# A change to a kernel

A Trainium2 kernel in raw Bass. Each change is traced through the code before it is run; then its result is given, and at the end why.

## The inputs

From the reference program:

~~~python
D_MODEL = 1024
BATCH = 1
SEQ = 256
DEPTH = 2
DEC_BATCH = 8
DEC_SEQ = 8
PAST_LEN = 1024
PAGE_SIZE = 128
N_MIXERS = 2
N_GDN_LAYERS = (DEPTH + 1) // 2
N_NSA_LAYERS = DEPTH // 2
RMS_EPS = 1e-6
GDN_QK_HEADS = 8
GDN_V_HEADS = 16
GDN_DK = 128
GDN_DV = 128
GDN_QK_DIM = GDN_QK_HEADS * GDN_DK
GDN_V_DIM = GDN_V_HEADS * GDN_DV
GDN_CONV_CH = 2 * GDN_QK_DIM + GDN_V_DIM
GDN_CONV_W = 4
GDN_CHUNK = 64
GDN_PROJ = GDN_CONV_CH + GDN_V_DIM + 2 * GDN_V_HEADS
NSA_HEADS = 16
NSA_KV_GROUPS = 4
NSA_GROUP_SIZE = NSA_HEADS // NSA_KV_GROUPS
NSA_DH = 64
NSA_Q_DIM = NSA_HEADS * NSA_DH
NSA_KV_DIM = NSA_KV_GROUPS * NSA_DH
NSA_N_KV = 6
NSA_N_GATES = 3
NSA_PROJ = NSA_Q_DIM + NSA_N_KV * NSA_KV_DIM + NSA_N_GATES * NSA_HEADS
CMP_STRIDE = 16
CMP_LEN = 2 * CMP_STRIDE
CMP_HIDDEN = 256
SEL_BLOCK = 64
SEL_TOPN = 8
WINDOW = 512
NSA_Q_BLOCK = 64
NEG_INF = -1e30
FORCE_SCORE = 1e9
D_FF = 2816
FFN_CONV_W = 3
kernel_name = "hybrid_gdn_nsa_convffn_step"
~~~

The reference program's inputs, by name, type and shape:

~~~text
x_prompt: float32 [1, 256, 1024]
x_sample: float32 [8, 8, 1024]
cache_nsa_kv: float32 [1, 80, 128, 4, 4, 64]
cache_nsa_win: float32 [1, 8, 512, 2, 4, 64]
state_gdn_s: float32 [1, 8, 16, 128, 128]
state_gdn_conv: float32 [1, 8, 3, 4096]
state_ffn_conv: float32 [2, 8, 2, 2816]
page_table: int32 [8, 8]
gdn_norm: float32 [1, 1024]
gdn_w_in: float32 [1, 1024, 6176]
gdn_conv_w: float32 [1, 4, 4096]
gdn_a_log: float32 [1, 16]
gdn_dt_bias: float32 [1, 16]
gdn_out_norm: float32 [1, 128]
gdn_w_out: float32 [1, 2048, 1024]
nsa_norm: float32 [1, 1024]
nsa_w_in: float32 [1, 1024, 2608]
nsa_cmp_pe: float32 [1, 2, 32, 64]
nsa_cmp_w1: float32 [1, 2, 32, 64, 256]
nsa_cmp_w2: float32 [1, 2, 256, 64]
nsa_w_out: float32 [1, 1024, 1024]
ffn_norm: float32 [2, 1024]
ffn_w_up: float32 [2, 1024, 5632]
ffn_conv_w: float32 [2, 3, 2816]
ffn_w_down: float32 [2, 2816, 1024]
final_norm: float32 [1024]
~~~

## The kernel

This version passes the check below. Parts that the changes do not touch are left out, as marked.

~~~python
from contextlib import ExitStack
import numpy as np
import concourse.bass as bass
from concourse import mybir
ALU = mybir.AluOpType
ACT = mybir.ActivationFunctionType
F32 = mybir.dt.float32
F32R = mybir.dt.float32r
I32 = mybir.dt.int32
AX = mybir.AxisListType
P = 128
D = 1024
KD = D // P
TP, NB, TQ = 256, 8, 8
TS = NB * TQ
T = TP + TS
EPS = 1e-6
QKH, VH, DK = 8, 16, 128
CONV_CH = (2 * QKH + VH) * DK
V_DIM = VH * DK
NCT = CONV_CH // P
# ... lines 22 to 59 left out
def split_count(name):
    return sum(SPLITS[name])
def constants():
    parts, where, at = [], {}, 0
    def put(name, a):
# ... lines 65 to 68 left out
        parts.append(full)
# ... lines 70 to 75 left out
    pad = lambda a: np.concatenate([a, np.zeros((P - a.shape[0], a.shape[1]))])
    put("ident", eye)
    put("ones", np.ones((P, P)))
    causal3 = np.concatenate([up, up, pad(up[:64, :64] * same8)], 1)
    eye3 = np.concatenate([eye, eye, pad(eye[:64, :64])], 1)
# ... lines 81 to 86 left out
    for k in range(3):
        m = low[k] * 1.0
        put(f"level{k}", np.concatenate([m, m, pad(m[:64, :64])], 1))
# ... lines 90 to 92 left out
    put("level0T", np.concatenate([m, m, pad(m[:64, :64])], 1))
# ... lines 94 to 130 left out
    return np.concatenate(parts, 1), where, base
class Steps:
    def __init__(self, sem, order, loop, lag):
        self.sem, self.order, self.at, self.first = sem, order, 0, len(order) if lag else 1 if loop else 0
        self.index = {name: n for n, name in enumerate(order)}
        assert len(self.index) == len(order)
    def step(self, name):
        assert self.order[self.at] == name, (name, self.order[self.at])
        self.at = (self.at + 1) % len(self.order)
        return 1
    def count(self, name, it=0):
        return it * len(self.order) + self.index[name] + 1 + self.first
    def all_before(self, it, extra=0):
        return it * len(self.order) + extra + self.first
class Space:
    def __init__(self, low, high, cut, size):
        self.low, self.high, self.cut, self.size, self.at = low, high, cut, size, 0
    def take(self, *dims, parts=P, off=None):
        n = int(np.prod(dims))
        if off is None:
            off = self.at
            self.at += n
        assert off + n <= self.size and (off >= self.cut or off + n <= self.cut), (off, n)
        ap = self.high[0:parts, off - self.cut:off - self.cut + n] if off >= self.cut else self.low[0:parts, off:off + n]
        return shaped(ap, dims)
def shaped(ap, dims):
    if len(dims) > 1:
        names = "abcd"[:len(dims)]
        ap = ap.rearrange(f"p ({' '.join(names)}) -> p {' '.join(names)}", **dict(zip(names, dims)))
# ... lines 160 to 162 left out
def build(nc, ins, outs, where, base_cols):
    ctx = ExitStack()
    with ctx:
        def sem(name):
            return ctx.enter_context(nc.semaphore(name))
        def steps(name, order, loop=False, lag=False):
            return Steps(sem(name), order, loop, lag)
        size, cut = 53072, 22840
        sbuf_low = ctx.enter_context(nc.sbuf_tensor("sbuf_resident", [P, cut], F32))
        sbuf_high = ctx.enter_context(nc.sbuf_tensor("sbuf_stages", [P, size - cut], F32))
        sbuf_at = nc._sbuf_addr_for_side(None) - 4 * size
        pages_sb = ctx.enter_context(nc.sbuf_tensor("page_rows", [1, 2 * NB * NPG], I32))
        psum = ctx.enter_context(nc.psum_tensor("psum", [P, 8, 512], F32))
        space = Space(sbuf_low, sbuf_high, cut, size)
# ... lines 177 to 183 left out
        def const(name, parts=P):
            at, n = where[name]
            return tables[0:parts, at:at + n]
        ident, ones = const("ident"), const("ones")
# ... lines 188 to 192 left out
        a_log = space.take(1, parts=VH)
        dt_bias = space.take(1, parts=VH)
# ... lines 195 to 209 left out
        eps_col = space.take(1)
# ... lines 211 to 235 left out
        space.at = phase
        x_tok = space.take(3, D)
        norm_rows = space.take(D, parts=5)
        g_rows = space.take(CONV_CH, parts=NB * GP + GW)
        f_rows = [space.take(FF, parts=NB * FP + FW) for _ in range(2)]
        e_rows = space.take(P, parts=32)
# ... lines 242 to 258 left out
        S1 = dict(pe=steps("turned", [f"g{n}" for n in range(NTURN)]),
                  dve=steps("turned_copied_dve", [f"g{n}" for n in range(0, NTURN, 2)]),
                  act=steps("turned_copied_act", [f"g{n}" for n in range(1, NTURN, 2)]))
        def pe_turns(pe):
            pe.wait_ge(const_in, 16)
            for n, (_, dst, items, rows) in enumerate(turns):
# ... lines 265 to 270 left out
                for src, r, col in items:
                    last = pe.transpose(psum[:, n % 8, col:col + r], src, ident[0:r, 0:r])
# ... lines 273 to 285 left out
        def dve_prepare(dve):
            dve.memset(eps_col, EPS)
# ... lines 288 to 292 left out
        def norm_stage(name, which, low=None, low_rounded=None, units=None):
            steps_of = dict(act=steps(f"{name}_act", ["square", "root"]),
                            pe=steps(f"{name}_pe", ["sum"]),
                            dve=steps(f"{name}_dve", ["inverse"] + [f"scaled{k}" for k in range(KD)]))
            pe_steps, act_steps, dve_steps = steps_of["pe"], steps_of["act"], steps_of["dve"]
            def act(eng):
# ... lines 299 to 301 left out
                eng.wait_ge(pe_steps.sem, pe_steps.count("sum"))
                eng.activation(rinv, psum[:, 0, 0:T], ACT.Sqrt, bias=eps_col, scale=1.0 / D).then_inc(act_steps.sem, act_steps.step("root"))
# ... lines 304 to 307 left out
            def pe(eng):
# ... lines 309 to 311 left out
                last.then_inc(pe_steps.sem, pe_steps.step("sum"))
            def dve(eng):
                for u in range(2 if low else 0):
                    low_part(eng, units, u, KD * 2)
                eng.wait_ge(act_steps.sem, act_steps.count("root"))
                eng.reciprocal(rinv, rinv).then_inc(dve_steps.sem, dve_steps.step("inverse"))
# ... lines 318 to 326 left out
            return dict(pe=pe, act=act, dve=dve)
# ... lines 328 to 443 left out
        space.at = phase
        qkv = space.take(NCT, T)
        z = space.take(VH, T)
        core = space.at
        conv_rows = space.take(CONV_CH, parts=NB * GP + GP)
        BT = 8
        NTILE = 2 * (NCT // 2)
        S3 = dict(tap=steps("gdn_first_tap", [f"tap{j}" for j in range(NTILE)]),
                  silu=steps("gdn_silu", [f"silu{j}" for j in range(NTILE)]),
                  conv=steps("gdn_conv", [x for j in range(NTILE) for x in conv_steps(f"{j}", GP)]))
# ... lines 454 to 459 left out
        def pe_gdn_in(pe):
# ... lines 461 to 464 left out
            with pe.Fori(0, NQ) as i:
                for j in range(4):
# ... lines 467 to 470 left out
                    for x in (2 * j, 2 * j + 1):
                        last = pe.transpose(psum[0:27, 4 + x // 4, (x % 4) * P:(x % 4 + 1) * P], tails[:, x, :], ident)
# ... lines 473 to 482 left out
        def act_gdn_in(act):
            act.sem_inc(rows_copied, 1)
            def silu(j):
                act.wait_ge(S3["conv"].sem, S3["conv"].count(conv_steps(f"{j}", GP)[-1]))
                silu_of_conv(act, qkv[:, j, :], conv_y[j % 2], GP).then_inc(S3["silu"].sem, S3["silu"].step(f"silu{j}"))
# ... lines 488 to 519 left out
                    act.dma_start(outs["gdn_conv_prompt"].rearrange("l b w c -> (l b w) c"), conv_rows[0:GP, :]).then_inc(conv_rows_stored, 16)
                    act.dma_start(outs["gdn_conv_sample"].rearrange("l b w c -> (l b w) c"), conv_rows[GP:27, :]).then_inc(conv_rows_stored, 16)
        def pool_gdn_in(pool):
            pool.wait_ge(ab_split, 1)
            pool.tensor_tensor(w_ab_lo, w_ab, w_ab_hi, ALU.subtract).then_inc(ab_split, 1)
            for j in range(NCT):
                u, l = j // 2, j % 2
                if j >= 2:
                    pool.wait_ge(S3["conv"].sem, S3["conv"].count(conv_steps(f"{j - 2}", GP)[-1]))
                put_history(pool, xpg[l], gconv[:, j, 0:NB * GP].rearrange("p (b c) -> p b c", b=NB), GP).then_inc(history_put, 1)
                pool.wait_ge(lane_free[l], read_count("gdn_in", 0, u, l))
                keep_tail(pool, xpg[l], tails[:, j % 8, :], GP).then_inc(tail_kept, 1)
            pool.wait_ge(conv_rows_stored, 32)
        def dve_gdn_in(dve):
            for j in range(NCT):
                u, l = j // 2, j % 2
                dve.wait_ge(S3["tap"].sem, S3["tap"].count(f"tap{j}"))
                later_taps(dve, S3["conv"], f"{j}", xpg[l], conv_y[l], lambda n: gconv[:, j, NB * GP + n:NB * GP + n + 1], GP)
                if l == 0:
                    low_part(dve, "gdn_in", u + 2, KD * 2)
            for u in range(NCT // 2 + 2, 24):
                low_part(dve, "gdn_in", u, KD * 2)
        space.at = core
        rows4 = space.take(4, T, parts=VH)
        gtok = space.take(3, 4, VH)
        scratch = space.at
        gx = [space.take(T, parts=VH) for _ in range(4)]
        ea = space.take(1, parts=VH)
# ... lines 548 to 557 stand in the diff
            act.wait_ge(small_in, 16 * 4)
            act.activation(gx[0], psum[0:VH, 7, 0:T], ACT.Exp, scale=-1.0).then_inc(act_steps.sem, act_steps.step("nbexp"))
            def squares(g):
# ... lines 561 to 582 stand in the diff
            dve.wait_ge(ab_done, 1)
            dve.wait_ge(small_in, 16 * 4)
            dve.tensor_scalar(gx[1], psum[0:VH, 6, 0:T], dt_bias, None, ALU.add).then_inc(dve_steps.sem, dve_steps.step("dt"))
            dve.wait_ge(dve_steps.sem, dve_steps.count("dt"))
            dve.tensor_scalar(gx[3], gx[1], 0.0, None, ALU.max).then_inc(dve_steps.sem, dve_steps.step("relu"))
            dve.wait_ge(act_steps.sem, act_steps.count("nbexp"))
# ... lines 589 to 594 stand in the diff
            dve.tensor_scalar(gx[3], gx[3], ea, -1.0, ALU.mult, ALU.mult).then_inc(dve_steps.sem, dve_steps.step("g"))
            dve.wait_ge(dve_steps.sem, dve_steps.count("g"))
            dve.tensor_tensor_scan(rows4[:, C_G, :], const("carry", VH), gx[3], 0.0, ALU.mult, ALU.add).then_inc(dve_steps.sem, dve_steps.step("scan"))
            dve.wait_ge(dve_steps.sem, dve_steps.count("scan"))
            g = rows4[:, C_G, :]
            dve.tensor_tensor(gx[3][:, 0:TP].rearrange("p (a b) -> p a b", a=2),
                                     g[:, P - 1:TP:P].unsqueeze(2).to_broadcast([VH, 2, P]),
# ... lines 602 to 625 stand in the diff
                    j = 4 * g + x
                    last = pe.matmul(psum[0:VH, 4, 0:T], pick_cols[:, VH - 1 - j:2 * VH - 1 - j], sq[g % 2][:, x, :], start=(j == 0), stop=(j == VH - 1))
                last.then_inc(S4["pe"].sem, S4["pe"].step(f"sum{g}"))
            def spread(j):
                if j >= 4:
                    pe.wait_ge(dve_steps.sem, dve_steps.count(f"out{j - 4}"))
# ... lines 632 to 647 stand in the diff
        kS = space.take(W3)
        qS = space.take(T)
        hd = []
        for _ in range(2):
            start = space.at
            h = dict(X=space.take(T), v=space.take(W3), at=space.take(W3), bts=space.take(W3), egc=space.take(T),
                     qkd=space.take(T), qd=space.take(T), kdec=space.take(3, P), S=space.take(2, P), S0=space.take(NB, P))
            h["spread"] = space.take(NB, P, off=start)
            h["rows"] = space.take(2, T, parts=VH, off=space.at)
            h["R"], h["vn"] = space.take(3, P), space.take(3, P)
            hd.append(h)
        ktok = space.take(3, P)
        kqmask = kmask_space.rearrange("p (b x c) -> p b x c", b=NB, x=2)
        for h in hd:
            h["P"] = h["bts"]
            h["Y"] = space.take(W3)
            h["dec"] = h["Y"][:, 0:T]
        row_src = [h["rows"] for h in hd]
        o_heads = qkv[:, 2 * QKH:, :]
        LEVELS = 7
        width = lambda k: T if k < 3 else TP
        both = lambda names: [f"{x}{h}" for x in names for h in range(2)]
        S5 = dict(
            pe=steps("core_pe", ["gram0", "ktok", "gram"] + both(["rows"]) + both(["at"])
                     + [f"{x}{k}{h}" for k in range(1, LEVELS) for x in "pxy" for h in range(2) if not (x == "x" and k == LEVELS - 1)]
                     + both(["vtok", "ks", "v0", "s1", "ks1", "v1", "s2", "o"]) + both(["snew"]), lag=True),
            dve=steps("core_dve", both(["row", "bts", "d", "cd", "at1", "at2", "qkd", "qd", "ya", "yb", "xa", "xb"])
                      + [f"{x}{k}{h}" for k in range(1, LEVELS) for x in "pxy" for h in range(2) if not (x == "x" and k == LEVELS - 1)]
                      + both(["rs", "vn0", "vns", "s1", "r1", "vn1", "s2"]) + both(["snew"]), lag=True),
            act=steps("core_act", ["k", "q"] + both(["v"]) + ["ktok"] + both(["egc", "dec", "kdec", "r"]) + both(["qs"]) + both(["o"]), loop=True),
            pool=steps("core_pool", ["kmask", "s0g0", "s0g1", "spread0", "spread1"], lag=True))
# ... lines 679 to 685 left out
        TURNED = 3
        turned = [space.take(4 * P, off=at + x * 4 * P) for x in range(TURNED)]
# ... lines 688 to 694 left out
        cv_stage = space.take(2, KV_DIM, off=gconv_at + 2 * NC2, parts=NCMP)
# ... lines 696 to 702 left out
        C = dict(
            pe=steps("cmp_pe", ["t0", "t1", "u0"] + [x for m in range(2, 8) for x in (f"t{m}", f"u{m - 1}")] + ["h0", "u7", "o"], lag=True),
            act=steps("cmp_act", [f"c{m}" for m in range(8)] + ["h0", "h1", "s"], loop=True))
# ... lines 706 to 752 left out
        def turn_rows(pe, u, m):
# ... lines 754 to 756 left out
            for j in range(4):
                c0 = (j % 2) * P
                last = pe.transpose(psum[:, T_BANK, j * P:(j + 1) * P], raw[m // 4][:, 2 * (m % 4) + j // 2, c0:c0 + P], ident)
            last.then_inc(C["pe"].sem, C["pe"].step(f"t{m}"))
        def hidden_part(pe, u, v, m, t):
            if t == 0:
                pe.wait_ge(C["act"].sem, C["act"].count(f"c{m}", u))
            for half in range(2):
                blocks = turned[m % TURNED].rearrange("p (x n) -> p x n", x=8)[:, :, half:half + NCMP]
# ... lines 766 to 787 left out
        def copy_turned_rows(act, u, m):
            act.wait_ge(C["pe"].sem, C["pe"].count(f"t{m}", u))
            act.wait_ge(C["pe"].sem, C["pe"].count(f"u{m - 3}", u) if m >= 3 else C["pe"].count(f"u{(6, 7, 5)[m]}", u - 1))
            for s2 in range(2):
                for g2 in range(2):
                    src = psum[64 * g2:64 * g2 + DH, T_BANK, 256 * s2:256 * (s2 + 1)].rearrange("p (a b) -> p a b", a=2)
                    dst = turned[m % TURNED][64 * s2:64 * s2 + DH].rearrange("p (a g b) -> p a g b", a=2, g=2)[:, :, g2, :]
                    last = act.copy(dst, src)
            last.then_inc(C["act"].sem, C["act"].step(f"c{m}"))
        def hidden_silu(act, u, v, t):
            act.wait_ge(C["pe"].sem, C["pe"].count("h0" if t == 0 else "u7", u))
            act.wait_ge(C["pe"].sem, C["pe"].count("o", u - 1))
            act.activation(cmp_hid[t], psum[:, H_BANK[t], 0:4 * NC2], ACT.Silu, bias=pe_bias[:, 2 * v + t:2 * v + t + 1]).then_inc(C["act"].sem, C["act"].step(f"h{t}"))
# ... lines 801 to 812 left out
        def pe_core(pe):
# ... lines 814 to 817 left out
            with pe.Fori(0, QKH // 2) as g:
                for v in range(2):
                    pe_core_pair(pe, 2 * g + v, v)
        def pe_core_pair(pe, i, v):
# ... lines 822 to 830 left out
            for u in range(3):
                last = pe.transpose(psum[:, B_BANK[1], u * P:(u + 1) * P], kS[:, u * P:(u + 1) * P], ident)
# ... lines 833 to 847 left out
            for h in range(2):
                pe.wait_ge(dve_steps.sem, dve_steps.count(f"at2{h}", i))
                for u in range(3):
                    last = pe.transpose(psum[:, B_BANK[h], u * P:(u + 1) * P], hd[h]["at"][:, u * P:(u + 1) * P], ident)
# ... lines 852 to 883 left out
            for h in range(2):
                pe.wait_ge(dve_steps.sem, dve_steps.count(f"p{LEVELS - 1}{h}", i))
                for u in range(3):
                    last = pe.transpose(psum[:, A_BANK[h], u * P:(u + 1) * P], hd[h]["v"][:, u * P:(u + 1) * P], ident)
# ... lines 888 to 916 left out
                pe.matmul(psum[:, B_BANK[h], P:2 * P], kS[:, P:2 * P], d["S"][:, 0, :], start=True, stop=True).then_inc(pe_steps.sem, pe_steps.step(f"ks1{h}"))
# ... lines 918 to 936 left out
            for h in range(2):
                d = hd[h]
                pe.wait_ge(pool_steps.sem, pool_steps.count(f"spread{h}", i))
                pe.wait_ge(act_steps.sem, act_steps.count(f"o{h}", i))
                pe.wait_ge(dve_steps.sem, dve_steps.count(f"s2{h}", i))
                for x, b in ((0, A_BANK[h]), (1, B_BANK[h])):
                    last = pe.matmul(psum[:, b, :], d["kdec"][0:TS, 2, :],
                                     d["spread"][0:TS, 4 * x:4 * x + 4, :].rearrange("p a b -> p (a b)"), start=True, stop=True)
                last.then_inc(pe_steps.sem, pe_steps.step(f"snew{h}"))
            compressed_rows(pe, i, v)
        def act_core(act):
# ... lines 948 to 955 left out
            with act.Fori(0, QKH // 2) as g:
                for v in range(2):
                    act_core_pair(act, g, 2 * g + v, v)
        def act_core_pair(act, g, i, v):
# ... lines 960 to 962 left out
            act.copy(kS[:, 0:T], one(qkv[:, bass.ds(QKH + i, 1), :])).then_inc(act_steps.sem, act_steps.step("k"))
            act.copy(qS, one(qkv[:, bass.ds(i, 1), :])).then_inc(act_steps.sem, act_steps.step("q"))
            act.wait_ge(S5["pool"].sem, S5["pool"].count("spread1", i - 1))
            act.wait_ge(pe_steps.sem, pe_steps.all_before(i))
            for h in range(2):
                act.copy(hd[h]["v"][:, 0:T], one(qkv[:, bass.ds(2 * QKH + 2 * i + h, 1), :])).then_inc(act_steps.sem, act_steps.step(f"v{h}"))
# ... lines 969 to 980 left out
            for h in range(2):
                for u in range(3):
                    last = act.activation(hd[h]["kdec"][:, u, :], ktok[:, u, :], ACT.Copy, scale=gtok[:, u, C_E, bass.ds(2 * i + h, 1)])
# ... lines 984 to 986 left out
            for h in range(2):
                act.wait_ge(pe_steps.sem, pe_steps.count(f"vtok{h}", i))
                for u in range(3):
                    r = P if u < 2 else TS
                    last = act.activation(hd[h]["R"][0:r, u, :], psum[0:r, A_BANK[h], u * P:(u + 1) * P], ACT.Copy,
                                          scale=gtok[0:r, u, C_B, bass.ds(2 * i + h, 1)])
                last.then_inc(act_steps.sem, act_steps.step(f"r{h}"))
            for h in range(2):
                act.wait_ge(pe_steps.sem, pe_steps.count(f"ks{h}", i))
                act.activation(hd[h]["vn"][TS:P, 2, :], psum[TS:P, B_BANK[h], 3 * P:4 * P], ACT.Copy,
                               scale=gtok[TS:P, 2, C_N, bass.ds(2 * i + h, 1)]).then_inc(act_steps.sem, act_steps.step(f"qs{h}"))
# ... lines 998 to 1005 left out
        def dve_core(dve):
# ... lines 1007 to 1013 left out
            for h in hd:
                dve.tensor_copy(h["qkd"][TS:P, TP:T], ident[TS:P, TS:P]).then_inc(pads, 1)
            col = lambda parts, u, c, i, h: gtok[0:parts, u, c, bass.ds(2 * i + h, 1)]
            with dve.Fori(0, QKH) as i:
                for h in range(2):
                    dve.wait_ge(pe_steps.sem, pe_steps.all_before(i))
                    dve.tensor_scalar(row_src[h], rows4[:, 0:2, :], ident[0:VH, bass.ds(2 * i + h, 1)], None, ALU.mult).then_inc(dve_steps.sem, dve_steps.step(f"row{h}"))
# ... lines 1021 to 1059 left out
                for k in range(1, LEVELS):
                    n = width(k)
                    for h in range(2):
                        dve.wait_ge(pe_steps.sem, pe_steps.count(f"p{k}{h}", i))
                        if k < 3:
                            dve.tensor_tensor(hd[h]["P"][:, 0:n], psum[:, A_BANK[h], 0:n], const(f"level{k}"), ALU.mult).then_inc(dve_steps.sem, dve_steps.step(f"p{k}{h}"))
                        else:
                            pair = lambda ap: ap.rearrange("p (a b) -> p a b", a=2)
                            dve.tensor_tensor(pair(hd[h]["P"][:, 0:n]), pair(psum[:, A_BANK[h], 0:n]),
                                                     const(f"level{k}").unsqueeze(1).to_broadcast([P, 2, P]), ALU.mult).then_inc(dve_steps.sem, dve_steps.step(f"p{k}{h}"))
# ... lines 1070 to 1075 left out
                for h in range(2):
                    dve.wait_ge(pe_steps.sem, pe_steps.count(f"ks{h}", i))
                    dve.wait_ge(act_steps.sem, act_steps.count(f"r{h}", i))
                    dve.scalar_tensor_tensor(out=hd[h]["R"][0:TS, 2, :], in0=psum[0:TS, B_BANK[h], 3 * P:4 * P], scalar=col(TS, 2, C_N, i, h),
# ... lines 1080 to 1087 left out
                    dve.tensor_copy(hd[h]["S"][:, 0, :], psum[:, B_BANK[h], 0:P]).then_inc(dve_steps.sem, dve_steps.step(f"s1{h}"))
                for h in range(2):
                    dve.wait_ge(pe_steps.sem, pe_steps.count(f"ks1{h}", i))
                    dve.scalar_tensor_tensor(out=hd[h]["R"][:, 1, :], in0=psum[:, B_BANK[h], P:2 * P], scalar=col(P, 1, C_N, i, h),
# ... lines 1092 to 1099 left out
                    dve.scalar_tensor_tensor(out=hd[h]["S"][:, 1, :], in0=hd[h]["S"][:, 0, :], scalar=hd[h]["egc"][:, TP - 1:TP],
                                                    in1=psum[:, B_BANK[h], 3 * P:4 * P], op0=ALU.mult, op1=ALU.add).then_inc(dve_steps.sem, dve_steps.step(f"s2{h}"))
# ... lines 1102 to 1106 left out
        def pool_core(pool):
            pool.sem_inc(S5["pool"].sem, S5["pool"].first)
            with pool.Fori(0, QKH // 2) as g:
                for v in range(2):
                    pool_core_pair(pool, g, 2 * g + v, v)
            pool.wait_ge(state_out, STATES * QKH + 16)
            for v in range(2):
                pool.wait_ge(cmp_out[v], 8 * UNITS_CMP + 16)
        def pool_core_pair(pool, g, i, v):
# ... lines 1116 to 1121 left out
            for x, src in ((0, kS), (1, qS)):
                last = pool.tensor_tensor(kqmask[:, :, x, :], const("col_seq").rearrange("p (b c) -> p b c", b=NB),
                                          src[:, TP:T].unsqueeze(1).to_broadcast([P, NB, TS]), ALU.mult)
            last.then_inc(pool_steps.sem, pool_steps.step("kmask"))
            for h in range(2):
                pool.wait_ge(pe_steps.sem, pe_steps.count(f"ks{h}", i))
                pool.tensor_tensor(hd[h]["S0"], hd[h]["S0"],
                                   hd[h]["egc"][:, TP + TQ - 1:T:TQ].unsqueeze(2).to_broadcast([P, NB, P]), ALU.mult).then_inc(pool_steps.sem, pool_steps.step(f"s0g{h}"))
            for h in range(2):
                pool.wait_ge(dve_steps.sem, dve_steps.count(f"vns{h}", i))
                pool.tensor_tensor(hd[h]["spread"][0:TS], hd[h]["vn"][0:TS, 2, :].unsqueeze(1).to_broadcast([TS, NB, P]),
                                   const("tok_seq", TS).unsqueeze(2).to_broadcast([TS, NB, P]), ALU.mult).then_inc(pool_steps.sem, pool_steps.step(f"spread{h}"))
        space.at = scratch
        sq6 = [space.take(2, T) for _ in range(2)]
        inv16 = space.take(T, parts=VH)
        SPREAD_BANKS = (4, 5, 6, 7)
        S6 = dict(pe=steps("gate_norm_pe", [f"sum{g}" for g in range(8)] + [f"wide{j}" for j in range(VH)]),
                  act=steps("gate_norm_act", [f"sq{g}" for g in range(8)] + ["root"]),
                  dve=steps("gate_norm_dve", [f"gated{g}" for g in range(4)] + ["inv"] + [f"out{j}" for j in range(VH)]))
        o_hi = rounded("gated_high", o_heads)
        o_lo = rounded("gated_low", z)
        def act_gate_norm(act):
            for g in range(8):
                if g >= 2:
                    act.wait_ge(S6["pe"].sem, S6["pe"].count(f"sum{g - 2}"))
                act.activation(sq6[g % 2], o_heads[:, 2 * g:2 * g + 2, :], ACT.Square).then_inc(S6["act"].sem, S6["act"].step(f"sq{g}"))
            act.wait_ge(S6["pe"].sem, S6["pe"].count("sum7"))
            act.activation(inv16, psum[0:VH, 0, 0:T], ACT.Sqrt, bias=eps_col[0:VH, :], scale=1.0 / DK).then_inc(S6["act"].sem, S6["act"].step("root"))
# ... lines 1150 to 1156 left out
        def pe_gate_norm(pe):
            for g in range(8):
# ... lines 1159 to 1162 left out
                last.then_inc(S6["pe"].sem, S6["pe"].step(f"sum{g}"))
            pe.wait_ge(S6["dve"].sem, S6["dve"].count("inv"))
            for j in range(VH):
                if j >= 4:
                    pe.wait_ge(S6["dve"].sem, S6["dve"].count(f"out{j - 4}"))
                pe.matmul(psum[:, SPREAD_BANKS[j % 4], 0:T], ident[0:VH, j:j + 1].to_broadcast([VH, P]), inv16, start=True, stop=True).then_inc(
                    S6["pe"].sem, S6["pe"].step(f"wide{j}"))
        def dve_gate_norm(dve):
# ... lines 1171 to 1177 left out
            dve.wait_ge(S6["act"].sem, S6["act"].count("root"))
            dve.reciprocal(inv16, inv16).then_inc(dve_steps.sem, dve_steps.step("inv"))
            for j in range(VH + 1):
                if j < VH:
                    dve.wait_ge(S6["pe"].sem, S6["pe"].count(f"wide{j}"))
# ... lines 1183 to 1201 left out
        def ffn_stage(l):
# ... lines 1203 to 1211 left out
            rows = space.take(FF, parts=18, off=dead)
# ... lines 1213 to 1218 left out
            tap_done = steps(f"ffn{l}_first_tap", [f"tap{u}" for u in range(NFT)])
            silu_done = steps(f"ffn{l}_silu", [f"silu{u}" for u in range(NFT)])
            conv_done = steps(f"ffn{l}_conv", [x for u in range(NFT) for x in conv_steps(f"{u}", FP)])
# ... lines 1222 to 1231 left out
            def pe(eng):
                def unit(i, j, from_tile=None):
                    multiply_unit(eng, up, i, j, tile, h_high, lambda k: low_rounded[:, k, :], KD, from_tile=from_tile)
                def turn_tail(i, j, done):
# ... lines 1236 to 1238 left out
                    ins_ = eng.transpose(psum[0:nt, 4, j * P:(j + 1) * P], tails[:, j, 0:nt], ident)
# ... lines 1240 to 1332 left out
            return dict(pe=pe, act=act, dve=dve, pool=pool, source=source, low=lambda k: x_low[:, k, :],
                        low_rounded=lambda k: low_rounded[:, k, :])
        def nsa_stages():
            space.at = phase
            n_tab = sum(n for at, n in where.values() if at >= base_cols)
# ... lines 1338 to 1346 left out
            cv = space.take(NB, KV_DIM, parts=NCMP)
            ckT_p = space.take(2, PCMP)
            cv_p = space.take(KV_DIM, parts=PCMP)
            att_in, w1_again_in = sem("attention_tables_in"), sem("w1_again_in")
            gates48 = space.take(T, parts=3 * HEADS)
            w_gate = space.take(KD, 3 * HEADS)
            gate_p = space.take(3, 3 * HEADS)
            gate_wide = space.take(NB, 3 * HEADS, parts=TS)
# ... lines 1355 to 1358 left out
            rows_s = space.take(NKV * KV_DIM, parts=TS)
# ... lines 1360 to 1394 left out
            def act_in(act):
                act.wait_ge(wg_in, 16)
                act.copy(w_gate_hi, w_gate).then_inc(gate_split, 1)
                for n in range(10):
                    for l in range(2):
# ... lines 1400 to 1403 left out
                        if n < 4:
                            ins_ = act.activation(qT[:, 2 * n + l, :], src, ACT.Copy, scale=float(DH) ** -0.5)
# ... lines 1406 to 1425 left out
            R = dict(pe=steps("rows_pe", [f"g{n}" for n in range(9)] + ["gt", "gw", "hk", "hv", "ok", "ov"]),
                     dve=steps("rows_dve", ["g0", "g2", "g4", "g6", "g8", "den", "gate", "gtok", "gwide", "gpick", "gsum"]
                               + [f"sub{n}" for n in range(8)] + ["k", "v"]),
                     act=steps("rows_act", ["g1", "g3", "g5", "g7", "gexp"] + [f"sub{n}" for n in range(8)] + ["hk", "hv"]))
# ... lines 1430 to 1432 left out
            def pe_rows(pe):
                pe_steps, dve_steps, act_steps = R["pe"], R["dve"], R["act"]
                for n, (tb, rows, q) in enumerate(groups):
                    if n >= 4:
                        pe.wait_ge((dve_steps if n % 2 == 0 else act_steps).sem, (dve_steps if n % 2 == 0 else act_steps).count(f"g{n - 4}"))
                    for j in range(4):
                        last = pe.transpose(psum[0:rows, n % 4, j * P:(j + 1) * P], kvT[:, 4 * q + j, tb * P:tb * P + rows], ident)
                    last.then_inc(pe_steps.sem, pe_steps.step(f"g{n}"))
                pe.wait_ge(dve_steps.sem, dve_steps.count("gate"))
                for tb, rows in ((0, P), (1, P), (2, TS)):
                    last = pe.transpose(psum[0:rows, 4, tb * 48:(tb + 1) * 48], gates48[:, tb * P:tb * P + rows], ident[0:48, 0:48])
# ... lines 1444 to 1483 left out
            def act_rows(act):
# ... lines 1485 to 1492 left out
                for kv, name in enumerate(("hk", "hv")):
                    act.wait_ge(pe_steps.sem, pe_steps.count(name))
                    for t in range(2):
                        last = act.activation(hid_p[:, kv, t * 60:(t + 1) * 60], psum[:, 6 + kv, t * 60:(t + 1) * 60], ACT.Silu,
                                              bias=pe_bias[:, 2 * kv + t:2 * kv + t + 1])
                    last.then_inc(act_steps.sem, act_steps.step(name))
            def dve_rows(dve):
# ... lines 1500 to 1505 left out
                dve.tensor_scalar(gates48, gates48, 1.0, None, ALU.add).then_inc(dve_steps.sem, dve_steps.step("den"))
                dve.wait_ge(dve_steps.sem, dve_steps.count("den"))
                dve.reciprocal(gates48, gates48).then_inc(dve_steps.sem, dve_steps.step("gate"))
# ... lines 1509 to 1511 left out
                dve.tensor_copy(gate_p[0:TS, 2, :], gt[0:TS, 2, :]).then_inc(dve_steps.sem, dve_steps.step("gtok"))
                dve.wait_ge(dve_steps.sem, dve_steps.count("gtok"))
                dve.tensor_tensor(gate_wide, gate_p[0:TS, 2, :].unsqueeze(1).to_broadcast([TS, NB, 48]),
                                         const("tok_seq", TS).unsqueeze(2).to_broadcast([TS, NB, 48]), ALU.mult).then_inc(dve_steps.sem, dve_steps.step("gwide"))
                dve.wait_ge(pe_steps.sem, pe_steps.count("gw"))
                dve.tensor_tensor(gate_pick, psum[:, 5, 0:NB * 48].rearrange("p (b c) -> p b c", b=NB),
                                         table("own_head").unsqueeze(1).to_broadcast([P, NB, 48]), ALU.mult).then_inc(dve_steps.sem, dve_steps.step("gpick"))
# ... lines 1519 to 1542 left out
            hs = [dict(s0=space.take(2, P), s1=space.take(2, TP), sc=space.take(2, PCMP), mx=space.take(2, 3), sm=space.take(2, 3),
                       c=space.take(2, 3), p0=space.take(2 * P), pc=space.take(2 * P, parts=PCMP), p1=space.take(4 * P)) for _ in range(2)]
            B2 = lambda names: [f"{x}{h}" for x in names for h in range(2)]
            A = dict(pe=steps("prompt_pe", B2(["s"]) + B2(["t"]) + B2(["o"]), loop=True),
                     dve=steps("prompt_dve", B2(["s0", "sc", "s1", "m0", "mc", "m1", "pc", "inv", "c", "p0", "o0", "o1", "o2"])),
                     act=steps("prompt_act", ["q"] + B2(["e", "p1"])))
            AO = dict(pe=steps("prompt_out_pe", [f"g{n}" for n in range(4)]),
                      dve=steps("prompt_out_dve", ["g0", "g2"]), act=steps("prompt_out_act", ["g1", "g3"]))
            def pe_prompt(pe):
                pe_steps, dve_steps, act_steps = A["pe"], A["dve"], A["act"]
                pe.sem_inc(pe_steps.sem, 1)
                for gp in range(2):
                    with pe.Fori(4 * gp, 4 * gp + 4) as i:
# ... lines 1556 to 1567 left out
                        for h in range(2):
# ... lines 1569 to 1572 left out
                            for x in range(2):
                                pe.transpose(b0[:, x * P:(x + 1) * P], d["s0"][:, x, :], ident)
                                pe.transpose(b0[0:PCMP, (2 + x) * P:(3 + x) * P], d["sc"][:, x, :], ident)
                                for y in range(2):
                                    last = pe.transpose(b1[:, (2 * x + y) * P:(2 * x + y + 1) * P], d["s1"][:, x, y * P:(y + 1) * P], ident)
# ... lines 1578 to 1592 left out
            def act_prompt(act):
                act_steps, dve_steps, pe_steps = A["act"], A["dve"], A["pe"]
                for gp in range(2):
                    with act.Fori(4 * gp, 4 * gp + 4) as i:
                        act.wait_ge(pe_steps.sem, pe_steps.all_before(i))
                        act.copy(qs, one(qT[:, bass.ds(i, 1), 0:TP])).then_inc(act_steps.sem, act_steps.step("q"))
                        for h in range(2):
                            d = hs[h]
                            act.wait_ge(dve_steps.sem, dve_steps.count(f"m1{h}", i))
                            for x in range(2):
                                act.activation(d["s0"][:, x, :], d["s0"][:, x, :], ACT.Exp, bias=d["mx"][:, 0, 1 + x:2 + x], accum_out=d["sm"][:, 0, 1 + x:2 + x])
                                act.activation(d["sc"][:, x, :], d["sc"][:, x, :], ACT.Exp, bias=d["mx"][:, x, 0:1], accum_out=d["sm"][:, x, 0:1])
                                last = act.activation(d["s1"][:, x, :], d["s1"][:, x, :], ACT.Exp, bias=d["mx"][:, 1, 1 + x:2 + x], accum_out=d["sm"][:, 1, 1 + x:2 + x])
# ... lines 1606 to 1609 left out
            def dve_prompt(dve):
                dve_steps, pe_steps, act_steps = A["dve"], A["pe"], A["act"]
                for gp in range(2):
                    with dve.Fori(4 * gp, 4 * gp + 4) as i:
                        for h in range(2):
# ... lines 1615 to 1618 left out
                            dve.scalar_tensor_tensor(out=d["s0"], in0=table("dist0").unsqueeze(1).to_broadcast([P, 2, P]), scalar=slope,
# ... lines 1620 to 1625 left out
                        for h in range(2):
                            d = hs[h]
                            slope = table("slopes")[:, bass.ds(i + 4 * gp + 4 * h, 1)]
                            dve.scalar_tensor_tensor(out=d["s1"], in0=table("dist1").unsqueeze(1).to_broadcast([P, 2, TP]), scalar=slope,
# ... lines 1630 to 1642 left out
                        for h in range(2):
                            dve.reciprocal(hs[h]["sm"], hs[h]["sm"]).then_inc(dve_steps.sem, dve_steps.step(f"inv{h}"))
                        for h in range(2):
                            dve.wait_ge(dve_steps.sem, dve_steps.count(f"inv{h}", i))
# ... lines 1647 to 1668 left out
            def pe_prompt_out(pe):
                for n, (tb, half) in enumerate(out_blocks):
                    for j in range(4):
                        c0 = (4 * half + j) * P
                        last = pe.transpose(psum[:, n, j * P:(j + 1) * P], o_tok[:, tb, c0:c0 + P], ident)
# ... lines 1674 to 1694 left out
            pcT = space.take(P, parts=NCMP)
# ... lines 1696 to 1698 left out
            pTn = space.take(2 * P, parts=TS)
# ... lines 1700 to 1702 left out
            F = dict(
                pe=steps("sample_pe", [f"t{n}" for n in range(6)] + ["cmp", "sel", "win", "pc", "ir", "is", "ptw", "pts", "ptn", "o", "ot"], lag=True),
                dve=steps("sample_dve", ["t0", "t2", "t4", "scmp", "mcmp", "icmp", "pcmp", "pc", "swin", "swn", "mwin", "ssel", "ssn",
                                         "ir", "is", "gt", "eq", "eqe", "gte", "rank", "pen", "spen", "msel", "pts1", "ptn", "inv", "c",
                                         "o0", "o1", "o2", "oT0", "oT1"], loop=True),
                act=steps("sample_act", ["q", "t1", "t3", "t5", "ecmp", "ewin", "ptw", "esel", "pts0"]))
# ... lines 1709 to 1733 left out
            def pe_sample(pe):
# ... lines 1735 to 1737 left out
                with pe.Fori(0, NB) as i:
                    pe.wait_ge(dve_steps.sem, dve_steps.all_before(i))
                    pe.wait_ge(k_in, 144 * (i + 1))
                    for n in range(6):
                        gp = n % 2
                        for j in range(4):
                            src = k_sel[:, 4 * (n // 2) + j, :] if n < 4 else k_win[:, j, :]
                            last = pe.transpose(psum[:, n, j * P:(j + 1) * P], src[:, gp * P:(gp + 1) * P], ident)
# ... lines 1746 to 1762 left out
                    pe.transpose(psum[:, 3, 0:P], sc_wide, ident).then_inc(pe_steps.sem, pe_steps.step("pc"))
# ... lines 1764 to 1768 left out
                    for j in range(4):
                        last = pe.transpose(psum[:, 2, j * P:(j + 1) * P], sw[:, j * P:(j + 1) * P], ident)
                    last.then_inc(pe_steps.sem, pe_steps.step("ptw"))
                    pe.wait_ge(act_steps.sem, act_steps.count("esel", i))
                    for j in range(8):
                        last = pe.transpose(psum[:, j // 4, (j % 4) * P:(j % 4 + 1) * P], ss[:, j * P:(j + 1) * P], ident)
                    last.then_inc(pe_steps.sem, pe_steps.step("pts"))
                    pe.transpose(psum[0:TS, 3, 0:P], ss[:, PAST:], ident)
                    pe.transpose(psum[0:TS, 3, P:2 * P], sw[:, WIN:], ident).then_inc(pe_steps.sem, pe_steps.step("ptn"))
# ... lines 1778 to 1789 left out
                    pe.transpose(psum[:, 7, 0:P], o_wide, ident).then_inc(pe_steps.sem, pe_steps.step("ot"))
            def act_sample(act):
# ... lines 1792 to 1794 left out
                with act.Fori(0, NB) as i:
# ... lines 1796 to 1806 left out
                    act.activation(sc, sc, ACT.Exp, bias=mx[:, 0:1], accum_out=sm[:, 0:1]).then_inc(act_steps.sem, act_steps.step("ecmp"))
                    act.wait_ge(dve_steps.sem, dve_steps.count("mwin", i))
                    act.activation(sw, sw, ACT.Exp, bias=mx[:, 2:3], accum_out=sm[:, 2:3]).then_inc(act_steps.sem, act_steps.step("ewin"))
# ... lines 1810 to 1816 left out
                    act.activation(ss, ss, ACT.Exp, bias=mx[:, 1:2], accum_out=sm[:, 1:2]).then_inc(act_steps.sem, act_steps.step("esel"))
                    act.wait_ge(pe_steps.sem, pe_steps.count("pts", i))
                    act.copy(pT[:, 0:4, :], psum[:, 0, :].rearrange("p (a b) -> p a b", a=4)).then_inc(act_steps.sem, act_steps.step("pts0"))
            def dve_sample(dve):
# ... lines 1821 to 1826 left out
                with dve.Fori(0, NB) as i:
# ... lines 1828 to 1836 left out
                    dve.reciprocal(sm[:, 0:1], sm[:, 0:1]).then_inc(dve_steps.sem, dve_steps.step("icmp"))
# ... lines 1838 to 1851 left out
                    dve.wait_ge(pe_steps.sem, pe_steps.count("is", i))
                    dve.tensor_copy(imp, psum[:, 5, 0:n14]).then_inc(dve_steps.sem, dve_steps.step("is"))
                    dve.wait_ge(dve_steps.sem, dve_steps.count("is", i))
# ... lines 1855 to 1868 left out
                    dve.tensor_tensor(blocks, blocks, pen.unsqueeze(2).to_broadcast([P, n14, SELB]), ALU.add).then_inc(dve_steps.sem, dve_steps.step("spen"))
# ... lines 1870 to 1876 left out
                    dve.reciprocal(sm[:, 1:3], sm[:, 1:3]).then_inc(dve_steps.sem, dve_steps.step("inv"))
                    dve.wait_ge(dve_steps.sem, dve_steps.count("inv", i))
# ... lines 1879 to 2212 left out
~~~

## The check

Each version is built for the chip and then run in the instruction-level simulator with its race detector on. The run must end, and the outputs must be finite and agree with the reference within bounds. A version can fail by a data race, a semaphore race, a deadlock, NaN or inf, wrong values, a read of memory that it has not written, or a refusal by the build. The simulator fills memory that was never written with NaN and refuses most reads of bytes that still belong to an earlier tile.

## Change 1, to the kernel above

~~~diff
--- before.py
+++ after.py
@@ -548,10 +548,10 @@
         sq = [space.take(4, T) for _ in range(2)]
         inv16 = space.take(T, parts=VH)
         C_G, C_B, C_E, C_N = range(4)
-        S4 = dict(pe=steps("gates_pe", [f"sum{g}" for g in range(4)] + [f"wide{j}" for j in range(4)] + ["turned"] + [f"wide{j}" for j in range(4, VH)]),
-                  dve=steps("gates_dve", ["pad", "dt", "relu", "den", "beta", "soft", "g", "scan", "gap0", "gap", "nb", "inv"]
-                            + [f"out{j}" for j in range(4)] + ["tok", "toks"] + [f"out{j}" for j in range(4, VH)]),
-                  act=steps("gates_act", ["nbexp", "sq0", "sq1", "abs", "expn", "log", "ea", "egap", "eg", "sq2", "sq3", "root"]))
+        S4 = dict(pe=steps("gates_pe", [f"sum{g}" for g in range(4)] + [f"wide{j}" for j in range(VH)] + ["turned"]),
+                  dve=steps("gates_dve", ["pad", "dt", "relu", "den", "beta", "inv"] + [f"out{j}" for j in range(8)] + ["soft", "g", "scan", "gap0", "gap"]
+                            + [f"out{j}" for j in range(8, 12)] + ["nb"] + [f"out{j}" for j in range(12, VH)] + ["tok", "toks"]),
+                  act=steps("gates_act", ["nbexp", "sq0", "sq1", "sq2", "sq3", "abs", "expn", "root", "log", "ea", "egap", "eg"]))
         def act_gates(act):
             act_steps, dve_steps = S4["act"], S4["dve"]
             act.wait_ge(ab_done, 1)
@@ -561,22 +561,20 @@
                 if g >= 2:
                     act.wait_ge(S4["pe"].sem, S4["pe"].count(f"sum{g - 2}"))
                 act.activation(sq[g % 2], qkv[:, 4 * g:4 * g + 4, :], ACT.Square).then_inc(act_steps.sem, act_steps.step(f"sq{g}"))
-            squares(0)
-            squares(1)
+            for g in range(4):
+                squares(g)
             act.wait_ge(dve_steps.sem, dve_steps.count("dt"))
             act.activation(gx[2], gx[1], ACT.Abs).then_inc(act_steps.sem, act_steps.step("abs"))
             act.wait_ge(act_steps.sem, act_steps.count("abs"))
             act.activation(gx[2], gx[2], ACT.Exp, scale=-1.0).then_inc(act_steps.sem, act_steps.step("expn"))
+            act.wait_ge(S4["pe"].sem, S4["pe"].count("sum3"))
+            act.activation(inv16, psum[0:VH, 4, 0:T], ACT.Sqrt, bias=eps_col[0:VH, :]).then_inc(act_steps.sem, act_steps.step("root"))
             act.wait_ge(act_steps.sem, act_steps.count("expn"))
             act.activation(gx[2], gx[2], ACT.Ln, bias=1.0).then_inc(act_steps.sem, act_steps.step("log"))
             act.activation(ea, a_log, ACT.Exp).then_inc(act_steps.sem, act_steps.step("ea"))
             act.wait_ge(dve_steps.sem, dve_steps.count("gap"))
             act.activation(rows4[:, C_E, :], gx[3], ACT.Exp).then_inc(act_steps.sem, act_steps.step("egap"))
             act.activation(gx[1], rows4[:, C_G, :], ACT.Exp).then_inc(act_steps.sem, act_steps.step("eg"))
-            squares(2)
-            squares(3)
-            act.wait_ge(S4["pe"].sem, S4["pe"].count("sum3"))
-            act.activation(inv16, psum[0:VH, 4, 0:T], ACT.Sqrt, bias=eps_col[0:VH, :]).then_inc(act_steps.sem, act_steps.step("root"))
         def dve_gates(dve):
             dve_steps, act_steps = S4["dve"], S4["act"]
             dve.memset(gtok, 0.0).then_inc(dve_steps.sem, dve_steps.step("pad"))
@@ -589,6 +587,14 @@
             dve.tensor_scalar(gx[0], gx[0], 1.0, None, ALU.add).then_inc(dve_steps.sem, dve_steps.step("den"))
             dve.wait_ge(dve_steps.sem, dve_steps.count("den"))
             dve.reciprocal(rows4[:, C_B, :], gx[0]).then_inc(dve_steps.sem, dve_steps.step("beta"))
+            def normed(j):
+                dve.wait_ge(S4["pe"].sem, S4["pe"].count(f"wide{j}"))
+                dve.scalar_tensor_tensor(out=qkv[:, j, :], in0=psum[:, j % 4, 0:T], scalar=float(DK) ** -0.5 if j < QKH else 1.0,
+                                         in1=qkv[:, j, :], op0=ALU.mult, op1=ALU.mult).then_inc(dve_steps.sem, dve_steps.step(f"out{j}"))
+            dve.wait_ge(act_steps.sem, act_steps.count("root"))
+            dve.reciprocal(inv16, inv16).then_inc(dve_steps.sem, dve_steps.step("inv"))
+            for j in range(8):
+                normed(j)
             dve.wait_ge(act_steps.sem, act_steps.count("ea"))
             dve.tensor_tensor(gx[3], gx[3], gx[2], ALU.add).then_inc(dve_steps.sem, dve_steps.step("soft"))
             dve.wait_ge(dve_steps.sem, dve_steps.count("soft"))
@@ -602,24 +608,20 @@
                                      g[:, 0:TP].rearrange("p (a b) -> p a b", a=2), ALU.subtract).then_inc(dve_steps.sem, dve_steps.step("gap0"))
             dve.tensor_tensor(seqs(gx[3][:, TP:T]), g[:, TP + TQ - 1:T:TQ].unsqueeze(2).to_broadcast([VH, NB, TQ]),
                                      seqs(g[:, TP:T]), ALU.subtract).then_inc(dve_steps.sem, dve_steps.step("gap"))
+            for j in range(8, 12):
+                normed(j)
             dve.wait_ge(act_steps.sem, act_steps.count("eg"))
             dve.scalar_tensor_tensor(out=rows4[:, C_N, :], in0=rows4[:, C_B, :], scalar=-1.0, in1=gx[1],
                                             op0=ALU.mult, op1=ALU.mult).then_inc(dve_steps.sem, dve_steps.step("nb"))
-            dve.wait_ge(act_steps.sem, act_steps.count("root"))
-            dve.reciprocal(inv16, inv16).then_inc(dve_steps.sem, dve_steps.step("inv"))
-            for j in range(VH):
-                if j == 4:
-                    dve.wait_ge(S4["pe"].sem, S4["pe"].count("turned"))
-                    turned = psum[:, 5, 0:3 * 4 * VH].rearrange("p (u c h) -> p u c h", u=3, c=4)
-                    dve.tensor_copy(gtok[:, 0:2], turned[:, 0:2]).then_inc(dve_steps.sem, dve_steps.step("tok"))
-                    dve.tensor_copy(gtok[TS:P, 2, C_N, :], turned[TS:P, 2, C_N, :])
-                    dve.tensor_copy(gtok[0:TS, 2], turned[0:TS, 2]).then_inc(dve_steps.sem, dve_steps.step("toks"))
-                dve.wait_ge(S4["pe"].sem, S4["pe"].count(f"wide{j}"))
-                dve.scalar_tensor_tensor(out=qkv[:, j, :], in0=psum[:, j % 4, 0:T], scalar=float(DK) ** -0.5 if j < QKH else 1.0,
-                                         in1=qkv[:, j, :], op0=ALU.mult, op1=ALU.mult).then_inc(dve_steps.sem, dve_steps.step(f"out{j}"))
+            for j in range(12, VH):
+                normed(j)
+            dve.wait_ge(S4["pe"].sem, S4["pe"].count("turned"))
+            turned = psum[:, 5, 0:3 * 4 * VH].rearrange("p (u c h) -> p u c h", u=3, c=4)
+            dve.tensor_copy(gtok[:, 0:2], turned[:, 0:2]).then_inc(dve_steps.sem, dve_steps.step("tok"))
+            dve.tensor_copy(gtok[TS:P, 2, C_N, :], turned[TS:P, 2, C_N, :])
+            dve.tensor_copy(gtok[0:TS, 2], turned[0:TS, 2]).then_inc(dve_steps.sem, dve_steps.step("toks"))
         def pe_gates(pe):
             act_steps, dve_steps = S4["act"], S4["dve"]
-            pe.wait_ge(dve_steps.sem, dve_steps.count("nb"))
             for g in range(4):
                 pe.wait_ge(act_steps.sem, act_steps.count(f"sq{g}"))
                 for x in range(4):
@@ -632,16 +634,15 @@
                 pe.matmul(psum[:, j % 4, 0:T], ident[0:VH, j:j + 1].to_broadcast([VH, P]), inv16, start=True, stop=True).then_inc(
                     S4["pe"].sem, S4["pe"].step(f"wide{j}"))
             pe.wait_ge(dve_steps.sem, dve_steps.count("inv"))
-            for j in range(4):
+            for j in range(VH):
                 spread(j)
+            pe.wait_ge(dve_steps.sem, dve_steps.count("nb"))
             for u, (c0, n) in enumerate(((0, P), (P, P), (TP, TS))):
                 for c in range(4):
                     at = (u * 4 + c) * VH
                     pe.transpose(psum[0:n, 5, at:at + VH], rows4[:, c, c0:c0 + n], ident[0:VH, 0:VH])
             at = (2 * 4 + C_N) * VH
             pe.matmul(psum[TS:P, 5, at:at + VH], gx[1][:, TP:T], ident[0:VH, 0:VH], start=True, stop=True).then_inc(S4["pe"].sem, S4["pe"].step("turned"))
-            for j in range(4, VH):
-                spread(j)
             pe_bias_products(pe)
         space.at = scratch
         W3 = 3 * P
~~~

### Trace

1. The hunks, in order.
- `S4`: the three order lists are permuted. pe becomes sum0-3, wide0-15, turned. dve puts inv and out0-7 before soft, out8-11 after gap, out12-15 after nb, and tok, toks last. act puts sq2, sq3 before abs and root before log. No allocation changes.
- `act_gates`: all four squares come first, and the Sqrt (bank 4 to `inv16`) sits between expn and log.
- `dve_gates`: `normed(j)` is defined. inv and out0-7 move before soft, out8-11 before nb, out12-15 after nb, and the `gtok` copies of bank 5 go last.
- `pe_gates`: the leading wait on "nb" goes. All 16 spreads (banks 0-3) precede a wait on "nb", then come the bank 5 transposes, the "turned" matmul and `pe_bias_products`.

2. Do the order lists match the issue order? `step` asserts it.
- ACT: nbexp, sq0-3, abs, expn, root, log, ea, egap, eg, as listed.
- DVE: pad, dt, relu, den, beta, inv, out0-7, soft, g, scan, gap0, gap, out8-11, nb, out12-15, tok, toks, as listed.
- PE: sum0-3, wide0-15, turned.
Each `count` is derived from the same list, so moved names get new values at every printed wait. Examples are inv 6, out0 7, out7 14, soft 15, gap 19, nb 24, out15 28 and toks 30. All asserts hold.

3. Can the three queues lock?
- ACT passes nbexp, sq0, sq1, then sq2 waits sum0. PE waits only sq0 for it, now that the "nb" wait is gone. sq3 waits sum1. abs waits dt, which DVE reaches after `ab_done` and `small_in` alone. root waits sum3, which needs sq3.
- DVE waits nbexp, then root, then does inv. PE waits inv, and wide0-3 run freely. wide4 waits out0, and DVE gives out0 after wide0.
- Middle: DVE gives out7, then waits ea. ACT reaches ea with no further wait on DVE beyond dt. PE wide8-11 wait out4-7, already given. DVE passes gap, then out8-11. ACT leaves its gap wait and gives egap, eg.
- Last: DVE gives nb after eg, then out12-15. wide12-15 wait out8-11, given before nb. PE then waits nb (24) and gives turned. DVE waits turned only after out15.
Every wait points to an earlier point of a chain that can run, so there is no cycle. Keeping the old first wait would have formed one (nb needs out8, which needs wide8), which explains its move.

4. What did the removed "nb" wait protect? PE now writes bank 4 as soon as sq0 is done. Banks 6 and 7, read by dt and nbexp, are not written by the sums. Bank 4 was used in the preceding stage: `psum[0:27, 4 + x // 4, ...]`. The printed `dve_gdn_in` has no PSUM row copy, and GpSimd cannot read PSUM, so the copies belong to ACT; their lines are left out. ACT's queue is strict FIFO by the Trainium skill's PSUM page, and sq0 stands behind them. Step 7 adds a second line of evidence.

5. Data in the gate chain.
- `gx[1]`: dt writes; abs and relu read; eg writes after waiting gap (19), which exceeds relu (3); abs is ahead of eg on ACT with its own completion waited.
- `gx[2]`: expn and log each have their self-wait; root in between touches bank 4, `eps_col` and `inv16`, not `gx[2]`. soft waits ea, behind log, so `gx[2]` and `ea` are both ready.
- `gx[3]`: relu precedes den, and DVE waits den (4) before beta, so soft does not read stale bytes.
- `rows4[:, C_B]`: beta is count 5; DVE later waits soft (15) and more before nb reads it. DVE's automatic per-op DRAIN alone does not make such a read safe; these waits do.
- `eg` covers egap on the same semaphore, and PE's wait for nb covers beta, scan, egap, eg and nb, all that the transposes and the `gx[1]` matmul read.

6. Normalisation. `normed(j)` overwrites `qkv[:, j, :]` in place. The first overwrite follows inv, which follows root, ACT's step 8, after sq3 (step 5). So all 16 squares read raw data. sq2 reuses `sq[0]` after sum0, sq3 reuses `sq[1]` after sum1. The sum group in bank 4 starts at j == 0 and stops at j == 15, with no other PE write to bank 4 between. wide4 overwrites bank 0 only after out0, wide15 bank 3 after out11. DVE's reciprocal of `inv16` is in place; PE waits inv. Operands and scalars are the old ones, so no legality question is new.

7. tok and toks now follow out15, and "turned" follows wide15. Could the next stage start after out15 and write `kS`/`qS` over `gx[1]`? Both start at `scratch`: `qS` occupies 384 to 704, `gx[1]` 320 to 640, so the overlap is real. The start of `act_core` is left out. Evidence on stage separation: `conv_rows` starts at `core` and is 4096 columns, while `gtok` occupies core+1280 to +1472. `dve.memset(gtok, 0.0)` is the first instruction in `dve_gates`, with no wait. Only `pool.wait_ge(conv_rows_stored, 32)` on Pool waits for the stores from `conv_rows`. For the base version to pass, something must hold DVE behind Pool at the stage boundary. That points to a join of all engines between stages, which also covers toks and turned. It is inference, not a printed line.

8. `pe_bias_products(pe)` now comes right after "turned", and its body is left out. If it wrote bank 5, DVE's tok copies could be reading it; formerly the wait out4 in spread(8) came after toks. Banks 0-3 were equally pending earlier, since only out11 was awaited; now nb also implies out11. Bank 4 was read by root long before. Only bank 5 would be a new exposure, and nothing printed says that bank is used.

9. Bank 5 itself: PE writes it after nb, DVE reads after turned, and its earlier use ended with the previous stage. `gtok` was zeroed by pad and the tok copies cover the same slices as before.

10. Weighing. All printed orders, waits and buffers close, with no deadlock and no changed arithmetic. The riskiest new access is the late read of bank 5 and `gx[1]` near the stage end. PE's nb wait and DVE's turned wait order it inside the stage, and the inferred stage join covers what follows. The unseen body of `pe_bias_products` keeps some doubt, with a data race as the likeliest failure. A pass is expected.

Verdict before the run: it passes the check (chance of passing: 83 in 100).

### Result

The version failed with a data race.

~~~text
RaceCondition: Single-core race (core 0)
WRITE(sbuf_stages) without proper synchronization with prior op WRITE(sbuf_stages) which is Activation instruction #231, but this WRITE is only synchronized with Activation instructions through #230.
Prior Instruction I-8271 : ACT Activation wait:S[gates_pe]>=4 out=[dt.float32@sbuf_stages_set+19784:[[30232, 16], [1, 320]]] in=[dt.float32@psum_set+2048:[[4096, 16], [1, 320]], dt.float32@sbuf_stages_set+1604:[[30232, 16], [1, 1]], 1, 0] func=ActivationFunctionType.Sqrt  update:S[gates_act]++1
Current Instruction I-8274 : ACT Activation out=[dt.float32@sbuf_stages_set+19784:[[30232, 16], [1, 1]]] in=[dt.float32@sbuf_resident_set+5621:[[22840, 16], [1, 1]], 0, 1, 0] func=ActivationFunctionType.Exp  update:S[gates_act]++1
~~~

## Trying a fix

The prior write is `root`, ACT's Sqrt of bank 4; the current write is `ea`, the Exp of `a_log`. Both start at `sbuf_stages` 19784. `ea` is taken after four `gx` of 320, at `scratch` + 1280. The gates functions look `inv16` up when they run, and the name has been bound again by then: in the gate-norm stage it follows `sq6`, 2 * 2 * 320 = 1280 columns, so it too starts at `scratch` + 1280. Moving `root` ahead of `ea` exposed the clash, and `inv16` is now live until wide15. A wait alone would let `ea` overwrite column 0. The gates need their own name and bytes apart from `ea`. The first 320 columns of `sq[0]`, from `scratch` + 1281, are dead once `root` has waited for sum3, and the old alias already used 319 of them.

~~~diff
--- before.py
+++ after.py
@@ -547,5 +547,5 @@
         ea = space.take(1, parts=VH)
         sq = [space.take(4, T) for _ in range(2)]
-        inv16 = space.take(T, parts=VH)
+        gates_inv16 = sq[0][0:VH, 0, :]
         C_G, C_B, C_E, C_N = range(4)
         S4 = dict(pe=steps("gates_pe", [f"sum{g}" for g in range(4)] + [f"wide{j}" for j in range(VH)] + ["turned"]),
@@ -569,5 +569,5 @@
             act.activation(gx[2], gx[2], ACT.Exp, scale=-1.0).then_inc(act_steps.sem, act_steps.step("expn"))
             act.wait_ge(S4["pe"].sem, S4["pe"].count("sum3"))
-            act.activation(inv16, psum[0:VH, 4, 0:T], ACT.Sqrt, bias=eps_col[0:VH, :]).then_inc(act_steps.sem, act_steps.step("root"))
+            act.activation(gates_inv16, psum[0:VH, 4, 0:T], ACT.Sqrt, bias=eps_col[0:VH, :]).then_inc(act_steps.sem, act_steps.step("root"))
             act.wait_ge(act_steps.sem, act_steps.count("expn"))
             act.activation(gx[2], gx[2], ACT.Ln, bias=1.0).then_inc(act_steps.sem, act_steps.step("log"))
@@ -593,5 +593,5 @@
                                          in1=qkv[:, j, :], op0=ALU.mult, op1=ALU.mult).then_inc(dve_steps.sem, dve_steps.step(f"out{j}"))
             dve.wait_ge(act_steps.sem, act_steps.count("root"))
-            dve.reciprocal(inv16, inv16).then_inc(dve_steps.sem, dve_steps.step("inv"))
+            dve.reciprocal(gates_inv16, gates_inv16).then_inc(dve_steps.sem, dve_steps.step("inv"))
             for j in range(8):
                 normed(j)
@@ -632,5 +632,5 @@
                 if j >= 4:
                     pe.wait_ge(dve_steps.sem, dve_steps.count(f"out{j - 4}"))
-                pe.matmul(psum[:, j % 4, 0:T], ident[0:VH, j:j + 1].to_broadcast([VH, P]), inv16, start=True, stop=True).then_inc(
+                pe.matmul(psum[:, j % 4, 0:T], ident[0:VH, j:j + 1].to_broadcast([VH, P]), gates_inv16, start=True, stop=True).then_inc(
                     S4["pe"].sem, S4["pe"].step(f"wide{j}"))
             pe.wait_ge(dve_steps.sem, dve_steps.count("inv"))
~~~

The Sqrt, the reciprocal and all 16 spreads now use columns that neither `gx` nor `ea` touches, and no later binding moves them. `root` waits for sum3, so every read of `sq[0]` is over before it writes; no square follows. Orders, counts and the gate-norm stage stay as they are. What remains is a fault hidden behind this one, likeliest in the left-out `pe_bias_products` or at the stage boundary, which outweighs any risk in the four lines. Chance of passing: 88 in 100.

The patched version passed the check.

The run confirms that `root` and `ea` no longer share bytes and that the reordered stage passes; the patched version was not run on a chip. The patch cures the fault, adds no wait and keeps all of the change. It ties the root's buffer to `sq[0]`, so "root" has to stay behind "sum3", as it already does. A take under a name of its own is another place. That the functions run after the later binding rests on left-out calls; the printed address supports it.

## Why change 1 failed

A nested function takes a name's value when it is called, as Python defines it, so the last binding before the call gives the address. That these two ACT writes needed synchronization between them, even on one engine, comes from the message. Before the change, "root" came last: its wait for "sum3" led through PE's wait for "nb", which follows "eg" and "g", so `ea` was finished and read.

On a chip. This kernel was not run on a chip.

The trace in hindsight. Step 5 failed. It says "`gx[2]` and `ea` are both ready", checking the wait but not whose bytes `ea` shares. Step 6 likewise took `inv16` to be the take beside `sq`, and step 1's "No allocation changes" settled nothing, because the moved `inv16` accesses resolve through a rebound name.

The evidence, apart from the place where the functions are called, was printed: a second `inv16 = space.take(T, parts=VH)` in the same `build`, and nested functions that use `inv16` without passing it in. Given the shared column, step 3's own remark that ACT reaches "ea" "with no further wait on DVE beyond dt" shows the Exp unordered with DVE's in-place reciprocal too.

The counts in step 2 and the offsets in step 7 recount correctly. Step 10's "All printed orders, waits and buffers close" was false for the same reason. Its doubt about bank 5 and `pe_bias_products` named no part of this fault, and the patched version passed with that code untouched.

To carry over, for the check. When a change reorders accesses inside nested functions, look for any rebinding, before they are called, of each buffer name they use, and work out the address from the last binding before the call; only then judge the waits.
